# A change to a kernel

A Trainium2 kernel in Tile. Each change is traced through the code before it is run; then its result is given, and at the end why.

## The inputs

From the reference program:

~~~python
D_MODEL = 1024
BATCH = 1
SEQ = 1024
DEPTH = 1
GRID_W = 64
CTX_LEN = 256
HEAD_DIM = 64
A_HEADS = 8
A_KV_HEADS = 2
A_WINDOW = 128
A_BLOCK = 128
B_HEADS = 8
NA_MAX_KH = 8
NA_KW = 16
NA_ROW_BLOCK = 2
A_WIDTH = A_HEADS * HEAD_DIM
A_KV_WIDTH = A_KV_HEADS * HEAD_DIM
B_WIDTH = B_HEADS * HEAD_DIM
MIX_WIDTH = A_WIDTH + B_WIDTH
IN_COLS = A_WIDTH + 2 * A_KV_WIDTH + 3 * B_WIDTH
FFN_HIDDEN = -(-8 * D_MODEL // (3 * 256)) * 256
N_MOD = 6
ROPE_BASE = 10000.0
EPS = 1e-6
kernel_name = "hybrid_window_neighbourhood_dit_block"
_drawn_inputs = setup_inputs
def setup_inputs(seed: int = 0) -> dict:
    key = jax.random.key(seed)
    ks = jax.random.split(key, 24)
    nrm = lambda k, shape: jax.random.normal(k, shape, dtype=jnp.float32)
    gain = lambda k, shape: 1.0 + 0.05 * nrm(k, shape)
    D = D_MODEL
    return {
        "x": nrm(ks[0], (BATCH, SEQ, D)),
        "c": nrm(ks[1], (BATCH, D)),
        "ctx": nrm(ks[2], (BATCH, CTX_LEN, D)),
        "c_ctx": nrm(ks[3], (D,)),
        "w_mod": nrm(ks[4], (DEPTH, D, N_MOD * D)) * (0.5 * D ** -0.5),
        "b_mod": 0.01 * nrm(ks[5], (DEPTH, N_MOD * D)),
        "norm1_g": gain(ks[6], (DEPTH, D)),
        "w_in": nrm(ks[7], (DEPTH, D, IN_COLS)) * D ** -0.5,
        "qn_a": gain(ks[8], (DEPTH, HEAD_DIM)),
        "kn_a": gain(ks[9], (DEPTH, HEAD_DIM)),
        "sink_a": 0.5 * nrm(ks[10], (DEPTH, A_HEADS)),
        "qn_b": gain(ks[11], (DEPTH, HEAD_DIM)),
        "kn_b": gain(ks[12], (DEPTH, HEAD_DIM)),
        "rpb_b": 0.1 * nrm(ks[13], (DEPTH, B_HEADS, 2 * NA_MAX_KH - 1, 2 * NA_KW - 1)),
        "on_a": gain(ks[14], (DEPTH, A_WIDTH)),
        "on_b": gain(ks[15], (DEPTH, B_WIDTH)),
        "w_out": nrm(ks[16], (DEPTH, MIX_WIDTH, D)) * MIX_WIDTH ** -0.5,
        "norm2_g": gain(ks[17], (DEPTH, D)),
        "w_gate": nrm(ks[18], (DEPTH, D, FFN_HIDDEN)) * D ** -0.5,
        "w_up": nrm(ks[19], (DEPTH, D, FFN_HIDDEN)) * D ** -0.5,
        "w_down": nrm(ks[20], (DEPTH, FFN_HIDDEN, D)) * FFN_HIDDEN ** -0.5,
    }
def setup_inputs(seed=0):
    import zlib
    import numpy as np
    out = dict(_drawn_inputs(seed))
    spreads = {}
    factors = {'b_mod': 3.014,
     'norm1_g': 5.676,
     'qn_a': 8.0,
     'kn_a': 8.0,
     'sink_a': 8.0,
     'qn_b': 8.0,
     'kn_b': 8.0,
     'rpb_b': 8.0,
     'on_a': 5.265,
     'on_b': 5.311,
     'norm2_g': 3.735}
    for name, (base, spread) in spreads.items():
        noise = np.random.default_rng([zlib.crc32(name.encode()), seed]).standard_normal(out[name].shape)
        drawn = base * np.exp(spread * noise) if base else spread * noise
        out[name] = __import__('jax').numpy.asarray(drawn.astype(out[name].dtype))
    for name, factor in factors.items():
        out[name] = (out[name] * factor).astype(out[name].dtype)
    return out
~~~

## The kernel

This version passes the check below. Parts that the changes do not touch are left out, as marked.

~~~python
import concourse.bass as bass
import concourse.tile as tile
from concourse import mybir
import numpy as np
F32 = mybir.dt.float32
F32R = mybir.dt.float32r
AF = mybir.ActivationFunctionType
ALU = mybir.AluOpType
AX = mybir.AxisListType
PSUM = bass.MemoryType.PSUM
DRAM = bass.MemoryType.DRAM
D = 1024
SEQ = 1024
CTX = 256
HD = 64
EPS = 1e-6
HID = 2816
NJ = HID // 128
# ... lines 19 to 22 left out
NA = 2
# ... lines 24 to 28 left out
UR = 13
US = 13
RW = 3
RL = 5
WMB = 3
MU = 2
LAG = 1
EQ = 6
# ... lines 37 to 43 stand in the diff
    return ap.bitcast(F32)
def block(tc, d, out, dbg=None):
    nc = tc.nc
    V, S, G, T = nc.vector, nc.scalar, nc.gpsimd, nc.tensor
    dbg = dbg or {}
    load = nc.sync.dma_start
    def dump(name, ap):
        if name in dbg:
            load(dbg[name], ap)
    def pool(name, bufs=1, space=None, side=None):
        kw = {}
        if space is not None:
            kw["space"] = space
        if side is not None:
            kw["side"] = side
        return tc.alloc_tile_pool(name=name, bufs=bufs, reuse_waits="tile", **kw)
    cons = pool("cons")
    ident = cons.tile([128, 128], F32, name="ident")
# ... lines 62 to 66 left out
    col = cons.tile([128, 72], F32, name="col")
    sil = cons.tile([128, 16], F32, name="sil")
    a1 = cons.tile([128, 8, 2], F32, name="a1")
    sh1 = cons.tile([128, 8, 2], F32, name="sh1")
# ... lines 71 to 86 left out
    g2_d = dram.tile([1, D], F32, name="g2_d")
    xn_d = dram.tile([SEQ, D], F32, name="xn_d")
    h2_d = dram.tile([8, 128, SEQ], F32, name="h2_d")
    f_d = dram.tile([NJ, 128, SEQ], F32, name="f_d")
    def rstd_of(p, ss, n, k, name):
        r = p.tile([128, k], F32, name=name, bufs=2)
        G.tensor_scalar(r, ss, 1.0 / n, EPS, ALU.mult, ALU.add)
        G.tensor_tensor(r, r, mhalf[:, :k], op=ALU.pow)
        return r
    def split(hi, lo, src, hi_eng, lo_eng):
        if hi_eng is S:
            S.activation(hi, src, AF.Copy)
        else:
            hi_eng.tensor_copy(hi, src)
# ... lines 101 to 107 stand in the diff
    KTa = keep.tile([128, 2, SEQ + CTX], F32R, name="KTa")
# ... lines 109 to 115 stand in the diff
        if tag == "i":
            return ps1.tile([128, 512], F32, name="pg", tag="g", bufs=4)
        if tag != "s":
            return pbank("pg", "g")
        if "t" in spare:
            return spare.pop("t")[:, 512:]
        spare["t"] = psA.tile([128, 1024], F32, name="pg", tag="s", bufs=2)
# ... lines 123 to 129 stand in the diff
    pcol = misc("pcol")
    T.transpose(pcol[:, :72], vrow, ident[:72, :72])
    V.tensor_copy(col, pcol[:, :72])
    S.activation(sil, col[:, 0:16], AF.Silu)
    bsc = cons.tile([128, 8], F32, name="bsc")
    V.tensor_scalar(bsc, col[:, 24:32], 1.0, None, ALU.add)
    silw = wk.tile([128, 8, 32], F32, name="silw", bufs=1)
    V.memset(silw, 0.0)
# ... lines 138 to 157 stand in the diff
                    "(k p) c -> p k c", p=128))
            w.append(wt)
        pr = misc("pr")
        for k in range(8):
            g = 32 * (k % 4)
            T.matmul(pr[g:g + 32, :256], silw[:, k], w[k // 4][:, k % 4].rearrange("p t c -> p (t c)"),
                     start=k < 4, stop=k >= 4)
        rows = g1[:, (dd % 4) * 256:(dd % 4) * 256 + 256].rearrange("p (t c) -> p t c", t=2)
        S.activation(rows.rearrange("p t c -> p (t c)"), pr[:, :256], AF.Copy)
        for t in range(2):
            T.matmul(pr[:, 256 + 2 * t:258 + 2 * t], rows[:, t], sel, start=True, stop=True)
        V.tensor_scalar(sh1[:, dd], pr[:, 256:258], col[:, 16 + dd:17 + dd], None, ALU.add)
        V.tensor_scalar(a1[:, dd], pr[:, 258:260], bsc[:, dd:dd + 1], col[:, 48 + dd:49 + dd],
                        ALU.add, ALU.mult)
# ... lines 172 to 189 stand in the diff
        hi = wp.tile([128, 512], F32R, name="whi", bufs=nw)
        lo = wp.tile([128, 512], F32R, name="wlo", bufs=nw)
        split(hi[:, :n], lo[:, :n], raw[:, :n], S, lo_eng)
        return hi, lo
# ... lines 194 to 229 stand in the diff
    dump("hTh", f(hTh))
# ... lines 231 to 241 stand in the diff
        V.tensor_copy(gw[:, :, 1], gv[:, :, 0])
        for j in range(2):
            V.tensor_tensor(ropet[:, 2 * j], ropet[:, 2 * j],
                            gain[:, j:j + 1].to_broadcast([128, 8, HD]), op=ALU.mult)
            V.tensor_tensor(ropet[:, 2 * j + 1], ropet[:, 2 * j + 1],
                            gsw[:, j:j + 1].to_broadcast([128, 8, HD]), op=ALU.mult)
        tb.update(ropet=ropet, gain=gain)
    waiting = []
    def store(dst, src, lag=2):
        waiting.append((dst, src))
# ... lines 252 to 259 left out
    def headnorm(ps, nh, p):
# ... lines 261 to 270 left out
        V.tensor_tensor(q3, q3, r.unsqueeze(2).to_broadcast([128, nh, HD]), op=ALU.mult)
        return qc
    def rope(qn, nh, m, j, p):
        n = nh * HD
        qv = qn[:, :n].rearrange("p (h e) -> p h e", e=HD)
        t1 = p.tile([128, 512], F32, name="t1", tag="w3")
        t2 = p.tile([128, 512], F32, name="t2", tag="w1")
        G.tensor_tensor(t1[:, :n].rearrange("p (h e) -> p h e", e=HD), qv,
                        tb["ropet"][:, 2 * j, m:m + 1].to_broadcast([128, nh, HD]), op=ALU.mult)
        q4 = qn[:, :n].rearrange("p (h s q) -> p h s q", s=4, q=16)
        t4 = t2[:, :n].rearrange("p (h s q) -> p h s q", s=4, q=16)
        r4 = tb["ropet"][:, 2 * j + 1, m].rearrange("p (s q) -> p s q", q=16)
        for s in range(4):
            V.tensor_tensor(t4[:, :, s], q4[:, :, s ^ 1],
# ... lines 285 to 291 stand in the diff
        (V if m % 2 else G).tensor_tensor(q3, q3, gkb[:, 0:1].to_broadcast([128, 8, HD]), op=ALU.mult)
# ... lines 293 to 311 stand in the diff
        S.activation(Va[:, m].rearrange("p g e -> p (g e)"), pg[:, 128:256], AF.Copy)
        qn = headnorm(pg[:, :128], 2, ip)
        if m < 8:
            kr = rope(qn, 2, m, 1, ip)
        else:
            kr = ip.tile([128, 512], F32, name="t1", tag="w3")
            V.tensor_tensor(kr[:, :128].rearrange("p (h e) -> p h e", e=HD),
                            qn[:, :128].rearrange("p (h e) -> p h e", e=HD),
                            tb["gain"][:, 1:2].to_broadcast([128, 2, HD]), op=ALU.mult)
        kk = ip.tile([128, 2, 2, HD], F32R, name="kk", bufs=1)
        kr3 = kr[:, :128].rearrange("p (h e) -> p h e", e=HD)
        V.tensor_copy(kk[:, :, 0], kr3)
        V.tensor_tensor(kk[:, :, 1], kr3, f(kk[:, :, 0]), op=ALU.subtract)
        pt = ps1.tile([128, 512], F32, name="ptx", tag="tr", bufs=2)
# ... lines 326 to 345 left out
    ws = wsplit(wl, RL, 8, 0, 512)
    for m in range(8):
        pg = gemm(m, ws, 512, "i")
# ... lines 349 to 352 left out
            qt[m - EQ] = a_q(0, m - EQ, ps1.tile([128, 512], F32, name="ptx", tag="tr", bufs=2))
# ... lines 354 to 359 left out
    wi = pool("wi2", side="right")
# ... lines 361 to 369 left out
    at = pool("at", bufs=2)
# ... lines 371 to 390 left out
    def a_front(i, g, Ps, QT):
        QTh, QTl = QT
        b0, nl, lo_o, cx_o, s0, m0, blocks = geo(i)
# ... lines 394 to 411 left out
        V.tensor_tensor(den, den, es, op=ALU.add)
# ... lines 413 to 416 left out
    def a_back(i, g, Ps):
# ... lines 418 to 421 left out
        for b, kb in enumerate(blocks):
            pt = pbank("pt")
# ... lines 424 to 446 left out
    def q_b(m, tag):
        pg = gemm(m, wsq, 512, tag)
# ... lines 449 to 459 left out
    def b_kv(hp_):
        KT = []
        for h in range(2):
            KTh = (ktp if hp_ > 1 else atb).tile([128, SEQ + CTX], F32R, name=f"KTb{hp_}{h}", bufs=1)
            for j0 in range(0, 10, 5):
                kk = atb.tile([128, 5, 128], F32, name="kkb", bufs=KKB)
                load(kk, kb_d[j0 * 128:(j0 + 5) * 128, 2 * hp_ + h].rearrange(
                    "(j p) a e -> p j (a e)", p=128))
                for j1, nj in ((0, 4), (4, 1)):
                    pt = pbank("pt")
# ... lines 470 to 476 stand in the diff
        qd = atb.tile([128, 2, 2, 2, HD], F32, name="qdb", bufs=QDB)
        for R in range(2):
            load(qd[:, R], qb_d[R * 512:(R + 1) * 512].rearrange("(r c) h a e -> r c (h a e)", c=64)[
                :, 16 * C:16 * C + 16, hp_ * 256:hp_ * 256 + 256])
        pt = pbank("pt")
        for R in range(2):
            for h in range(2):
                T.transpose(pt[:, (2 * R + h) * 128:(2 * R + h + 1) * 128],
                            qd[:, R, h].rearrange("p a e -> p (a e)"), ident)
        QTh = atb.tile([128, 4, 128], F32R, name="QThb", bufs=QB)
        QTl = atb.tile([128, 4, 128], F32R, name="QTlb", bufs=QB)
        split(QTh.rearrange("p h c -> p (h c)"), QTl.rearrange("p h c -> p (h c)"), pt, S, V)
# ... lines 489 to 503 left out
    def b_front(hp_, C, Ps, QT, bias):
# ... lines 505 to 508 left out
        for R in range(2):
            r0 = 4 * R
            for h in range(2):
# ... lines 512 to 515 left out
                if R == 0:
                    s = scores([(256, kc, 256), (512, kl, 384)], QTh[:, j], QTl[:, j])
                    s0, m0 = 256, 384
                else:
                    s = scores([(128, kl, 384), (512, kc, 256)], QTh[:, j], QTl[:, j])
                    s0, m0 = 128, 0
# ... lines 522 to 531 left out
    def b_back(hp_, C, Ps, vp):
        po = psA.tile([128, 512], F32, name="pO", tag="o", bufs=1)
        order = [(1, 3, 0), (2, 4, 1), (4, 0, 3), (5, 1, 4), (0, 2, None), (3, None, 2)]
        for n_, (rg, x0, x1) in enumerate(order):
            if n_ < 5:
                if n_ == 4:
                    x1 = order[5][2]
                pt = pbank("pt")
# ... lines 540 to 575 left out
    wsv = None
    def fill(u):
        nonlocal wsv
        if u < 6:
            q_b(2 + u, "g")
            if u == 5:
                wsv = wsplit(wi, RW, 8, 1792, 512)
        elif u < 14:
            v_b(u - 6, wsv, "g")
    def mod_steps():
        for ch in (2, 3, 4, 5, 0, 1):
            acc = g1[:, (ch % 2) * 512:(ch % 2) * 512 + 512]
# ... lines 588 to 664 left out
    def bank():
        if psT is None:
            return pbank("pg", "g")
        return psT.tile([128, 512], F32, name="pf", tag="pf", bufs=8)
    def bank_t():
        if psT is None:
            return pbank("pt")
        return bank()
    def load_wo(grp):
        ws = []
        for c in range(4):
            raw = op.tile([128, D], F32, name="woraw", tag="xt", bufs=XTB)
            if grp == 0:
                load(raw[0:64], d["w_out"][c * 64:c * 64 + 64])
# ... lines 679 to 685 stand in the diff
        return ws
    def in_base(src):
        base = op.tile([128, D], F32, name="xt", bufs=XTB)
        load(base, src)
        return base
    def out_proj(o, ws, r, base, dst, nb=1, add=G):
        hi = op.tile([128, 4, 128], F32R, name="oh", bufs=nb)
        lo = op.tile([128, 4, 128], F32R, name="ol", bufs=nb)
        split(hi, lo, o, V, V)
        for ch in range(2):
            pg = bank()
# ... lines 697 to 733 left out
        S.activation(sq, xa, AF.Square, accum_out=ss)
# ... lines 735 to 737 left out
    def out_b2(t, sq):
        for half in range(2):
            pt = bank_t()
# ... lines 741 to 743 left out
            hf = op.tile([128, 4, 128], F32, name="hf2", bufs=2)
            for c in range(4):
# ... lines 746 to 749 left out
                else:
                    S.activation(hf[:, c], pt[:, c * 128:(c + 1) * 128], AF.Identity,
                                 scale=a2[:, q:q + 1], bias=sh2[:, q:q + 1])
# ... lines 753 to 791 left out
    fw = pool("fw", side="right")
# ... lines 793 to 798 left out
    B = {}
    for nm_ in ("11", "21"):
        B[nm_] = [f1a.tile([128, 4, 512], F32R, name=f"B{nm_}{x}") for x in "hl"]
# ... lines 802 to 807 left out
    for q in range(8):
        x = h2_in(q, 0)
        hi, lo = B["21" if q >= 4 else "11"]
        split(hi[:, q % 4], lo[:, q % 4], x, S, G if q % 2 else V)
    def fcomb(x, y, op_):
        t = fw.tile([128, 4, 128], F32, name="fs", bufs=4)
        G.tensor_tensor(t, x, y, op=op_)
        return t
    def fhl(x):
        t = fw.tile([128, 2, 4, 128], F32R, name="fwhl", bufs=8)
        split(t[:, 0], t[:, 1], x, S, V)
        return t
    def ffn_w(w, jp, early):
        raws = []
        for c in range(2):
            raw = fw.tile([128, 4, 256], F32, name="fraw", bufs=3)
# ... lines 824 to 850 left out
    def ev(name, tag="e", bufs=8):
        return fw.tile([128, 512], F32, name=name, tag=tag, bufs=bufs)
    FW = (d["w_gate"], d["w_up"])
    def mm(pf, P, n, first):
        for k in range(4):
            prod(pf, P, n, k, first, True)
    def ahead(jp):
        res = []
        for w in FW:
            P = {}
            for n, c in ((1, 0), (2, 1)):
                raw = fw.tile([128, 4, 128], F32, name="fah", tag="fs", bufs=4)
                load(raw, w[c * 512:(c + 1) * 512, jp * 256:jp * 256 + 128].rearrange(
                    "(k p) c -> p k c", p=128))
                P[n] = fhl(raw)
            pb = bank()
            mm(pb, P, 1, True)
            p1 = ev("p1")
# ... lines 869 to 875 stand in the diff
            res.append((p1, s0))
        load(f_d[2 * jp, :, 0:512], s0)
        return res
    def mod_g2():
        for half in range(2):
            c0 = 5 * D + half * 512
            for k in range(8):
                w = fw.tile([128, 512], F32, name="gw", tag="fs", bufs=4)
                load(w, wm[k * 128:(k + 1) * 128, c0:c0 + 512])
                if k == 0:
                    V.tensor_scalar(acc2, w, sil2[:, 0:1], None, ALU.mult)
                else:
                    V.scalar_tensor_tensor(acc2, w, sil2[:, k:k + 1], acc2, ALU.mult, ALU.add)
                yield
            pm = bank()
            T.matmul(pm, ones2, acc2, start=True, stop=True)
            bb = ev("gb")
            load(bb, d["b_mod"][:, c0:c0 + 512].to_broadcast([128, 512]))
# ... lines 894 to 904 stand in the diff
                if n == 1 and early:
                    p1 = early[which][0]
                    continue
                pb[n] = bank()
                mm(pb[n], P, n, True)
                if n == 1:
                    p1 = ev("p1")
                    S.activation(p1, pb[1], AF.Copy)
                elif n == 5:
                    p5 = ev("p5")
                    S.activation(p5, pb[5], AF.Copy)
                elif n == 7:
                    V.tensor_tensor(p5, pb[7], p5, op=ALU.add)
                else:
                    V.tensor_tensor(p1, pb[6], p1, op=ALU.add)
            u2, v = p1, p5
            for n, o in ((2, 1), (3, 5), (4, 7)):
                if n == 2 and early:
# ... lines 923 to 929 stand in the diff
                V.tensor_tensor(s[2], pb[7], u2, op=ALU.add)
                G.tensor_tensor(s[3], u2, v, op=ALU.add)
                for x in s[1:]:
                    S.activation(x, x, AF.Silu)
                gate = s
            else:
                if not early:
                    V.tensor_tensor(gate[0], pb[1], gate[0], op=ALU.mult)
                G.tensor_tensor(v, u2, v, op=ALU.add)
                G.tensor_tensor(gate[3], v, gate[3], op=ALU.mult)
                for n, o in ((5, 1), (7, 2)):
# ... lines 941 to 949 stand in the diff
        if j == 0:
            out_b2(*late[0])
            out_b2(*late[1])
    op.release()
    wop.release()
    ob.release()
    cons.release()
# ... lines 957 to 966 stand in the diff
            return t
# ... lines 968 to 1019 stand in the diff
            for i, ((ah, al), (bh, bl)) in enumerate(ops):
                l = slice(t * 128, t * 128 + 128)
                e = last and i == len(ops) - 1
                T.matmul(pds[t], ah[:, l], bh, start=first and i == 0, stop=False,
# ... lines 1024 to 1039 stand in the diff
            load(rows(out[0], m)[:, :, (c % 2) * 512:(c % 2) * 512 + 512], acc[c, t])
        def add(pds, cs, done=False):
            for t in range(4):
                V.tensor_tensor(acc[cs, t], pds[t], acc[cs, t], op=ALU.add)
# ... lines 1044 to 1062 stand in the diff
                S.activation(u2[t], pa[t], AF.Copy)
            else:
                V.tensor_tensor(u2[t], pa[t], u2[t], op=ALU.add)
# ... lines 1066 to 1082 stand in the diff
    fw.release()
    psT.release()
    dram.release()
def _rope_const():
    t = np.arange(SEQ)
    inv = (1.0 / (np.float32(10000.0) ** (np.arange(16, dtype=np.float32) / np.float32(16)))).astype(np.float32)
    cs, sn = [], []
    for pos in (t // 64, t % 64):
        ang = pos.astype(np.float32)[:, None] * inv[None, :]
        c, s = np.cos(ang), np.sin(ang)
        cs += [c, c]
        sn += [-s, s]
# ... lines 1095 to 1101 stand in the diff
def _mask_const():
    q = np.arange(128)[:, None]
    j = np.arange(384)[None, :]
    m = np.where(np.abs(j - 128 - q) <= 128, 0.0, NEG).astype(np.float32)
    z = np.zeros((128, 256), np.float32)
    return np.concatenate([z, m, z], 1)
def _bias_index():
    idx = np.full((3, 128, 1024), 466, np.int64)
    qr, qc = np.divmod(np.arange(128), 16)
# ... lines 1111 to 1160 left out
~~~

## The check

Each version is built for the chip and then run in the instruction-level simulator with its race detector on. The run must end, and the outputs must be finite and agree with the reference within bounds. A version can fail by a data race, a semaphore race, a deadlock, NaN or inf, wrong values, a read of memory that it has not written, or a refusal by the build. The simulator fills memory that was never written with NaN and refuses most reads of bytes that still belong to an earlier tile. Tile gives a tile its slot at its first write; tiles of one tag take their slots in the order in which the code first writes them, while other ready work may be reordered; a deadlock over slots is found when the kernel is built. The race detector takes semaphore waits and drains, with what follows from them, as order. Queue order serves between TensorE's matmuls and transposes, except in the row-tile case below; on another engine it does not order a compute instruction's write after an earlier compute instruction's read, whatever the distance. It also counts as data races, when nothing orders them, two engines on one PSUM bank and 32-partition quadrant, reads included; two matmuls from different row tiles of one tiling mode into one bank and quadrant; and two Pool instructions in which different Q7 cores both read or both write the same 16 partitions, the cores being counted from each operand's start partition. A wait on an engine's compute instruction covers its earlier compute instructions. Most reads of SBUF or PSUM bytes last written under another tensor's name are refused, padding included.

## Change 1, to the kernel above

~~~diff
--- before.py
+++ after.py
@@ -37,7 +37,20 @@
 KLB = 1
 XTB = 4
 FR = 1
-DS = 3
+GS = 1
+XB = 8
+HLB = 17
+XTE = (0, 2)
+SGB = 5
+TEN = "GVV"
+KTE = (1,)
+WOE = ()
+WOG = ()
+MV = 5
+MR = 7
+XO = (0, 1, 10, 2, 3, 11, 12, 13, 14, 4, 15, 5, 16, 6, 17, 7, 8, 9)
+DS = (1, 3, 3, 3)
+DC0 = 2
 DLO = 14
 DLG = (4, 9, 13)
 def f(ap):
@@ -101,7 +114,11 @@
         lo_eng.tensor_tensor(lo, src, f(hi), op=ALU.subtract)
     hp = pool("h", side="right")
     hTh = hp.tile([128, 8, SEQ], F32R, name="hTh")
-    hTl = hp.tile([128, 8, SEQ], F32R, name="hTl")
+    hl = {}
+    def low(p, k, dt, name):
+        if p < 2:
+            return hp.tile([128, 512], dt, name=name, tag="hl", bufs=HLB)
+        return hcp.tile([128, CTX], dt, name=name, tag="hcl", bufs=9)
     ip = pool("ip", bufs=2, side="right")
     wi = pool("wi0", side="right")
     keep = pool("keep")
@@ -109,7 +126,6 @@
     Va = keep.tile([128, 10, 2, 64], F32, name="Va")
     hcp = pool("hc")
     hcTh = hcp.tile([128, 8, CTX], F32R, name="hcTh")
-    hcTl = hcp.tile([128, 8, CTX], F32R, name="hcTl")
     ps1 = pool("ps1", space=PSUM)
     spare = {}
     def gtile(tag):
@@ -123,7 +139,6 @@
         return spare["t"][:, :512]
     def misc(name):
         return ps1.tile([128, 512], F32, name=name, tag="misc", bufs=2)
-    xp = pool("xp", side="right")
     wk = pool("wk0", bufs=3, side="right")
     vrow = wk.tile([72, 128], F32, name="vrow", bufs=1)
     load(vrow, d["vecs"])
@@ -138,20 +153,33 @@
     V.tensor_copy(silw[:, :, 0:2], sil.rearrange("p (s k) -> p k s", s=2))
     sel = wk.tile([128, 2], F32, name="sel", bufs=1)
     load(sel, d["sel"])
-    xts = []
+    xT = {}
     def load_x(i):
-        xt = xp.tile([128, D], F32, name=f"x{i}", tag="x", bufs=5)
+        xt = wk.tile([128, D], F32, name=f"x{i}", tag="in", bufs=XB)
         load(xt, d["x"][i * 128:(i + 1) * 128] if i < 8 else d["ctx"][(i - 8) * 128:(i - 7) * 128])
-        xts.append(xt)
         ss = wk.tile([128, 1], F32, name="ss")
         S.activation(sr, xt, AF.Square, accum_out=ss)
         r = rstd_of(wk, ss, D, 1, "rx")
         V.tensor_scalar(xt, xt, r, None, ALU.mult)
+        p, m = divmod(i, 4)
+        if m == 0:
+            xT[p] = [low(p, k, F32, f"xT{p}{k}") for k in range(8)]
+        for half in range(2):
+            pt = ps1.tile([128, 512], F32, name="ptx", tag="tr", bufs=2)
+            for c in range(4):
+                T.transpose(pt[:, c * 128:(c + 1) * 128],
+                            xt[:, (4 * half + c) * 128:(4 * half + c + 1) * 128], ident)
+            for c in range(4):
+                dst = xT[p][4 * half + c][:, m * 128:m * 128 + 128]
+                if c in XTE:
+                    V.tensor_copy(dst, pt[:, c * 128:(c + 1) * 128])
+                else:
+                    S.activation(dst, pt[:, c * 128:(c + 1) * 128], AF.Copy)
     wm = d["w_mod"]
     def mods(dd):
         w = []
         for kk in range(2):
-            wt = wk.tile([128, 4, 2, 128], F32, name="wm1", bufs=WMB)
+            wt = wk.tile([128, 4, 2, 128], F32, name="wm1", tag="in", bufs=XB)
             for t in range(2):
                 c0 = t * D + dd * 128
                 load(wt[:, :, t], wm[kk * 512:(kk + 1) * 512, c0:c0 + 128].rearrange(
@@ -172,18 +200,12 @@
     def hpart(dd, part):
         n = 512 if part < 2 else 256
         lc = 0 if part < 2 else 1
-        pt = ps1.tile([128, 512], F32, name="ptx", tag="tr", bufs=2)
-        for m in range(n // 128):
-            T.transpose(pt[:, m * 128:(m + 1) * 128],
-                        xts[part * 4 + m][:, dd * 128:(dd + 1) * 128], ident)
+        hi = hTh[:, dd, part * 512:part * 512 + 512] if part < 2 else hcTh[:, dd]
         hf = wk.tile([128, 512], F32, name="hf", bufs=2)
-        V.tensor_scalar(hf[:, :n], pt[:, :n], a1[:, dd, lc:lc + 1], sh1[:, dd, lc:lc + 1],
+        V.tensor_scalar(hf[:, :n], xT[part][dd], a1[:, dd, lc:lc + 1], sh1[:, dd, lc:lc + 1],
                         ALU.mult, ALU.add)
-        if part < 2:
-            hi, lo = (t_[:, dd, part * 512:part * 512 + 512] for t_ in (hTh, hTl))
-        else:
-            hi, lo = hcTh[:, dd], hcTl[:, dd]
-        split(hi, lo, hf[:, :n], S, V if dd % 2 else G)
+        hl[part, dd] = low(part, dd, F32R, f"hl{part}{dd}")
+        split(hi, hl[part, dd], hf[:, :n], S, V if dd % 2 else G)
     def wsplit_k(wp, nr, nw, c0, n, k, lo_eng):
         raw = wi.tile([128, 512], F32, name="wraw", bufs=nr)
         load(raw[:, :n], d["w_in"][k * 128:(k + 1) * 128, c0:c0 + n])
@@ -194,36 +216,39 @@
     def wsplit(wp, nr, nw, c0, n):
         return [wsplit_k(wp, nr, nw, c0, n, k, V if k % 2 else G) for k in range(8)]
     def lhs(m):
-        if m < 8:
-            return hTh, hTl, m * 128
-        return hcTh, hcTl, (m - 8) * 128
+        return (hTh, m * 128) if m < 8 else (hcTh, (m - 8) * 128)
     def gemm_k(pg, m, k, w, n):
-        xh, xl, o = lhs(m)
+        xh, o = lhs(m)
         l = xh[:, k, o:o + 128]
         T.matmul(pg[:, :n], l, w[0][:, :n], start=k == 0, stop=False)
         T.matmul(pg[:, :n], l, w[1][:, :n], start=False, stop=False)
-        T.matmul(pg[:, :n], xl[:, k, o:o + 128], w[0][:, :n], start=False, stop=k == 7)
+        T.matmul(pg[:, :n], hl[m // 4, k][:, m % 4 * 128:m % 4 * 128 + 128], w[0][:, :n], start=False, stop=k == 7)
     def gemm(m, ws, n, tag):
         pg = gtile(tag)
         for k in range(8):
             gemm_k(pg, m, k, ws[k], n)
         return pg
+    def h_kb(dd):
+        ws.append(wsplit_k(wi, RL, 8, 1280, 512, dd, V))
+        hpart(dd, 0)
+        for m in range(NF):
+            gemm_k(pgs[m], m, dd, ws[dd], 512)
     gkb = cons.tile([128, 2, HD], F32, name="gkb")
     for j, nm in enumerate(("qn_b", "kn_b")):
         load(gkb[:, j], d[nm].to_broadcast([128, HD]))
     V.scalar_tensor_tensor(gkb[:, 0], gkb[:, 0], 0.125, gkb[:, 1], ALU.mult, ALU.mult)
     NF = 4
-    load_x(0), load_x(1), load_x(2), load_x(3)
     ws = []
     pgs = [gtile("i") for _ in range(NF)]
-    for dd in range(8):
-        mods(dd)
-        ws.append(wsplit_k(wi, RL, 8, 1280, 512, dd, V))
-        hpart(dd, 0)
-        for m in range(NF):
-            gemm_k(pgs[m], m, dd, ws[dd], 512)
-        if dd >= 2:
-            load_x(2 + dd)
+    for c in XO:
+        if c < 10:
+            load_x(c)
+            if c == 3:
+                h_kb(0)
+            continue
+        mods(c - 10)
+        if c > 10:
+            h_kb(c - 10)
     for part in (1, 2):
         for dd in range(8):
             hpart(dd, part)
@@ -231,11 +256,12 @@
     tb = {}
     def rope_tables(ipc):
         ropet = ipc.tile([128, 4, 8, HD], F32, name="ropet")
-        load(ropet, d["rope"].rearrange("f (i p) d -> p f i d", p=128))
+        load(ropet, d["rope"])
         gain = ipc.tile([128, 2, HD], F32, name="gain")
         for j, nm in enumerate(("qn_a", "kn_a")):
             load(gain[:, j], d[nm].to_broadcast([128, HD]))
-        gsw = ipc.tile([128, 2, HD], F32, name="gsw")
+        gsw = ip.tile([128, 512], F32, name="gsw", tag="w1")[:, :2 * HD].rearrange(
+            "p (g e) -> p g e", g=2)
         gv = gain[:, 0:2].rearrange("p g (b s q) -> p (g b) s q", b=2, s=2)
         gw = gsw.rearrange("p g (b s q) -> p (g b) s q", b=2, s=2)
         V.tensor_copy(gw[:, :, 0], gv[:, :, 1])
@@ -285,7 +311,14 @@
                             r4[:, s:s + 1].to_broadcast([128, nh, 16]), op=ALU.mult)
         V.tensor_tensor(t1[:, :n], t1[:, :n], t2[:, :n], op=ALU.add)
         return t1
+    wk.release()
+    ipc = pool("ipc", side="right")
+    wl = pool("wl", side="right")
     for m in range(10):
+        if m == MV:
+            wsv = wsplit(wl, RL, 8, 1792, 512)
+        if m == MR:
+            rope_tables(ipc)
         pg = pgs[m] if m < NF else gemm(m, ws, 512, "i")
         qn = headnorm(pg, 8, ip)
         q3 = qn.rearrange("p (h e) -> p h e", e=HD)
@@ -293,19 +326,13 @@
         khl = wi.tile([128, 8, 2, HD], F32R, name="khl", bufs=KLB)
         split(khl[:, :, 0], khl[:, :, 1], q3, S, V)
         store(kb_d[m * 128:(m + 1) * 128], f(khl), LAG)
-    wk.release()
-    xp.release()
-    ipc = pool("ipc", side="right")
-    rope_tables(ipc)
-    wl = pool("wl", side="right")
     def v_b(m, ws, tag):
         pg = gemm(m, ws, 512, tag)
         vv = ip.tile([128, 512], F32, name="vv", tag="w3")
         S.activation(vv, pg, AF.Copy)
         store(vb_d[m * 128:(m + 1) * 128], vv, LAG if tag == "i" else 0)
-    ws = wsplit(wl, RL, 8, 1792, 512)
     for m in (8, 9):
-        v_b(m, ws, "i")
+        v_b(m, wsv, "i")
     ws = wsplit(wi, RL, 8, 512, 256)
     for m in (8, 9, 0, 1, 2, 3, 4, 5, 6, 7):
         pg = gemm(m, ws, 256, "i")
@@ -470,7 +497,10 @@
                     for j in range(nj):
                         T.transpose(pt[:, j * 128:(j + 1) * 128], kk[:, j1 + j], ident)
                     o = (j0 + j1) * 128
-                    V.tensor_copy(KTh[:, o:o + nj * 128], pt[:, :nj * 128])
+                    if (j0 > 0) + 2 * (j1 > 0) in KTE:
+                        S.activation(KTh[:, o:o + nj * 128], pt[:, :nj * 128], AF.Copy)
+                    else:
+                        V.tensor_copy(KTh[:, o:o + nj * 128], pt[:, :nj * 128])
             KT.append(KTh)
         kvs[hp_] = KT
     def b_q(hp_, C):
@@ -679,7 +709,13 @@
                 load(raw[64:128], d["w_out"][256 + c * 64:256 + c * 64 + 64])
             else:
                 load(raw, d["w_out"][512 + c * 128:512 + (c + 1) * 128])
-            V.tensor_scalar(raw, raw, col[:, 64 + 4 * grp + c:65 + 4 * grp + c], None, ALU.mult)
+            r = col[:, 64 + 4 * grp + c:65 + 4 * grp + c]
+            if c in WOE:
+                S.activation(raw, raw, AF.Copy, scale=r)
+            elif c in WOG:
+                G.tensor_scalar(raw, raw, r, 1.0, ALU.mult, ALU.mult)
+            else:
+                V.tensor_scalar(raw, raw, r, None, ALU.mult)
             hl = wop.tile([128, 2, D], F32R, name="wo", bufs=4)
             split(hl[:, 0], hl[:, 1], raw, S, V if c % 2 else G)
             ws.append(hl)
@@ -869,7 +905,7 @@
             S.activation(p1, pb, AF.Copy)
             mm(pb, P, 2, False)
             if not res:
-                s0 = ev("sg", "sg", 5)
+                s0 = ev("sg", "sg", SGB)
                 S.activation(s0, pb, AF.Silu)
             else:
                 V.tensor_tensor(s0, pb, s0, op=ALU.mult)
@@ -894,11 +930,58 @@
             V.tensor_tensor(bb, pm, bb, op=ALU.add)
             load(g2_d[:, half * 512:half * 512 + 512], bb[0:1])
     g2_steps = mod_g2()
+    nhl = [3]
+    def dhl():
+        i = nhl[0] % 15
+        nhl[0] += 1
+        if i < 11:
+            t = fw.tile([128, 2, 512], F32R, name="dhl", tag="fraw" if i < 3 else "fwhl",
+                        bufs=3 if i < 3 else 8)
+            return t[:, 0], t[:, 1]
+        return [fw.tile([128, 512], F32R, name="dhe", tag="e", bufs=8) for _ in range(2)]
+    def dop(x):
+        i = nhl[0]
+        hi, lo = dhl()
+        split(hi, lo, x, S, G if i % DLO in DLG else V)
+        return hi, lo
+    def dcomb(x, y, op_, t=None):
+        if t is None:
+            t = fw.tile([128, 512], F32, name="dt", tag="fs", bufs=4)
+        (V if first[0] and next(turn) % DC0 else G).tensor_tensor(t, x, y, op=op_)
+        return t
+    first = [True]
+    turn = iter(range(1000))
+    def raw_in(a, b, k):
+        load(b, d["w_down"][k * 128:(k + 1) * 128].rearrange("p (c n) -> p c n", c=2))
+        if isinstance(a, list):
+            for c in range(2):
+                load(a[c], f_d[k, :, c * 512:c * 512 + 512])
+        else:
+            load(a, f_d[k].rearrange("p (c n) -> p c n", c=2))
+            a = a[:, 0], a[:, 1]
+        V.tensor_tensor(b, b, g2, op=ALU.mult)
+        return a, (b[:, 0], b[:, 1])
+    def raws(pairs):
+        res = [[raw_in(draw(), draw(), 2 * j + r) for j in pairs] for r in range(2)]
+        return [(x[0], y[0], x[1], y[1]) for x, y in zip(*res)]
+    def pair0():
+        w = [fw.tile([128, 2, 512], F32, name="dr0", tag="fraw", bufs=3) for _ in range(3)]
+        a2_ = [fw.tile([128, 512], F32, name="da0", tag="fs", bufs=4) for _ in range(2)]
+        g2_in()
+        x, y = raw_in(w[0], w[1], 0), raw_in(a2_, w[2], 1)
+        r = x[0], y[0], x[1], y[1]
+        return r, (dop(r[0][0]), dop(r[2][0]))
+    g2 = fw.tile([128, 2, 512], F32, name="g2", tag="g2", bufs=1)
+    def g2_in():
+        load(g2.rearrange("p c n -> p (c n)"), g2_d.to_broadcast([128, D]))
     def group(jp, early=None):
+        p0 = None
         gate = []
         for which, w in enumerate(FW):
             P = ffn_w(w, jp, early)
-            if jp >= 2:
+            if jp == NJ // 2 - 1 and which:
+                p0 = pair0()
+            if jp >= GS:
                 next(g2_steps, None)
             pb = {}
             for n in (1, 5, 7, 6):
@@ -923,7 +1006,7 @@
                     continue
                 mm(pb[o], P, n, False)
             if which == 0:
-                s = [early[0][1] if early else ev("sg", "sg", 5)] + [ev("sg", "sg", 5) for _ in range(3)]
+                s = [early[0][1] if early else ev("sg", "sg", SGB)] + [ev("sg", "sg", SGB) for _ in range(3)]
                 if not early:
                     S.activation(s[0], pb[1], AF.Silu)
                 V.tensor_tensor(s[1], pb[5], u2, op=ALU.add)
@@ -941,9 +1024,8 @@
                     c = ev("uc")
                     V.tensor_tensor(c, pb[n], u2, op=ALU.add)
                     G.tensor_tensor(gate[o], c, gate[o], op=ALU.mult)
-        for o in range(1 if early else 0, 4):
-            r, c = divmod(o, 2)
-            load(f_d[2 * jp + r, :, c * 512:(c + 1) * 512], gate[o])
+        return [(f_d[2 * jp + o // 2, :, o % 2 * 512:o % 2 * 512 + 512], gate[o])
+                for o in range(1 if early else 0, 4)], p0
     early = []
     for j in range(NA):
         early.append(ahead(j))
@@ -957,10 +1039,12 @@
     f1b = pool("f1b")
     for nm_ in ("T1", "T3", "T2", "22", "T4"):
         B[nm_] = [f1b.tile([128, 4, 512], F32R, name=f"B{nm_}{x}") for x in "hl"]
+    E = {"V": V, "G": G}
+    TE = [E[x] for x in TEN]
     for k in range(4):
         b11, b12, b21, b22 = (h2_in(k + 4 * r, c) for r in range(2) for c in range(2))
         def comb(name, x, y, eng, eng2=V):
-            t = ev(name, "sg", 5)
+            t = ev(name, "sg", SGB)
             eng.tensor_tensor(t, x, y, op=ALU.subtract)
             hi, lo = B[name]
             split(hi[:, k], lo[:, k], t, S, eng2)
@@ -968,52 +1052,23 @@
         t1 = comb("T1", b12, b11, V)
         comb("T3", b22, b12, V)
         t2 = comb("T2", b22, t1, V)
-        split(B["22"][0][:, k], B["22"][1][:, k], b22, S, G)
-        comb("T4", b21, t2, G, G)
+        split(B["22"][0][:, k], B["22"][1][:, k], b22, S, TE[0])
+        comb("T4", b21, t2, TE[1], TE[2])
     for jp in range(NJ // 2):
-        group(jp, early[jp] if jp < NA else None)
+        fs, p0 = group(jp, early[jp] if jp < NA else None)
+        if jp < NJ // 2 - 1:
+            for x in fs:
+                load(*x)
     f1b.release()
     f1a.release()
     dn = pool("dn")
     dr = pool("dr", side="right")
     nraw = [0]
     def draw():
-        i = nraw[0] // 6 % 3
+        i = nraw[0] % 18
         nraw[0] += 1
-        return (dr if i == 2 else dn).tile([128, 2, 512], F32, name="draw", tag=f"d{i}", bufs=6)
-    nhl = [0]
-    def dhl():
-        i = nhl[0] % 15
-        nhl[0] += 1
-        if i < 11:
-            t = fw.tile([128, 2, 512], F32R, name="dhl", tag="fraw" if i < 3 else "fwhl",
-                        bufs=3 if i < 3 else 8)
-            return t[:, 0], t[:, 1]
-        return [fw.tile([128, 512], F32R, name="dhe", tag="e", bufs=8) for _ in range(2)]
-    def dop(x):
-        i = nhl[0]
-        hi, lo = dhl()
-        split(hi, lo, x, S, G if i % DLO in DLG else V)
-        return hi, lo
-    def dcomb(x, y, op_, t=None):
-        if t is None:
-            t = fw.tile([128, 512], F32, name="dt", tag="fs", bufs=4)
-        G.tensor_tensor(t, x, y, op=op_)
-        return t
-    def raws(pairs):
-        res = []
-        for r in range(2):
-            for j in pairs:
-                k = 2 * j + r
-                a, b = draw(), draw()
-                load(b, d["w_down"][k * 128:(k + 1) * 128].rearrange("p (c n) -> p c n", c=2))
-                load(a, f_d[k].rearrange("p (c n) -> p c n", c=2))
-                V.tensor_tensor(b, b, g2, op=ALU.mult)
-                res.append((a, b))
-        n = len(pairs)
-        return [(res[i][0], res[n + i][0], res[i][1], res[n + i][1]) for i in range(n)]
-    g2 = fw.tile([128, 2, 512], F32, name="g2", tag="acc4", bufs=1)
-    load(g2.rearrange("p c n -> p (c n)"), g2_d.to_broadcast([128, D]))
+        p, t, n = ((dr, 0, 4), (dn, 1, 8), (dn, 2, 4), (dr, 3, 2))[(i >= 4) + (i >= 12) + (i >= 16)]
+        return p.tile([128, 2, 512], F32, name="draw", tag=f"d{t}", bufs=n)
     acc, u2 = {}, {}
     def dprod(pds, ops, first, last):
         for t in range(4):
@@ -1024,16 +1079,13 @@
                          skip_group_check=True)
                 T.matmul(pds[t], ah[:, l], bl, start=False, stop=False, skip_group_check=True)
                 T.matmul(pds[t], al[:, l], bh, start=False, stop=True, skip_group_check=True)
-    SEG = [range(i, min(i + DS, NJ // 2)) for i in range(0, NJ // 2, DS)]
+    SEG = [range(1 + sum(DS[:i]), 1 + sum(DS[:i + 1])) for i in range(len(DS))]
     for si, pairs in enumerate(SEG):
         rw = raws(pairs)
-        if not acc:
-            for c in (0, 3, 2, 1):
-                for t in range(4):
-                    x = (dr if c == 1 else dn).tile([128, 512], F32, name=f"acc{c}{t}", bufs=1)
-                    m = (c // 2) * 4 + t
-                    load(x, xn_d[m * 128:(m + 1) * 128, (c % 2) * 512:(c % 2) * 512 + 512])
-                    acc[c, t] = x
+        ops = []
+        if si == 0:
+            rw.insert(0, p0[0])
+            ops.append(p0[1])
         end = si == len(SEG) - 1
         def out_c(c, t):
             m = (c // 2) * 4 + t
@@ -1044,19 +1096,29 @@
                 if done and end:
                     out_c(cs, t)
         pa = [bank() for _ in range(4)]
-        dprod(pa, [(dop(a1_[:, 0]), dop(b1_[:, 0])) for a1_, a2_, b1_, b2_ in rw], True, True)
+        ops += [(dop(a1_[0]), dop(b1_[0])) for a1_, a2_, b1_, b2_ in rw[len(ops):]]
+        dprod(pa, ops, True, True)
+        if not acc:
+            for c in (0, 3, 2, 1):
+                for t in range(4):
+                    x = (dr if c == 1 else dn).tile([128, 512], F32, name=f"acc{c}{t}", bufs=1)
+                    m = (c // 2) * 4 + t
+                    load(x, xn_d[m * 128:(m + 1) * 128, (c % 2) * 512:(c % 2) * 512 + 512])
+                    acc[c, t] = x
+            for x in fs:
+                load(*x)
         add(pa, 0)
         pb = [bank() for _ in range(4)]
-        dprod(pb, [(dop(dcomb(a1_[:, 0], a1_[:, 1], ALU.subtract)),
-                    dop(dcomb(b2_[:, 1], b1_[:, 1], ALU.subtract)))
+        dprod(pb, [(dop(dcomb(a1_[0], a1_[1], ALU.subtract)),
+                    dop(dcomb(b2_[1], b1_[1], ALU.subtract)))
                    for a1_, a2_, b1_, b2_ in rw], True, True)
         add(pb, 3)
         for a1_, a2_, b1_, b2_ in rw:
-            dcomb(a1_[:, 1], a2_[:, 1], ALU.add, a1_[:, 1])
-            dcomb(a1_[:, 1], a1_[:, 0], ALU.subtract, a1_[:, 0])
-            dcomb(b1_[:, 1], b1_[:, 0], ALU.subtract, b1_[:, 1])
-            dcomb(b2_[:, 1], b1_[:, 1], ALU.subtract, b1_[:, 0])
-        dprod(pa, [(dop(a1_[:, 0]), dop(b1_[:, 0])) for a1_, a2_, b1_, b2_ in rw], False, True)
+            dcomb(a1_[1], a2_[1], ALU.add, a1_[1])
+            dcomb(a1_[1], a1_[0], ALU.subtract, a1_[0])
+            dcomb(b1_[1], b1_[0], ALU.subtract, b1_[1])
+            dcomb(b2_[1], b1_[1], ALU.subtract, b1_[0])
+        dprod(pa, [(dop(a1_[0]), dop(b1_[0])) for a1_, a2_, b1_, b2_ in rw], False, True)
         for t in range(4):
             if si == 0:
                 u2[t] = dr.tile([128, 512], F32, name=f"u2{t}", bufs=1)
@@ -1066,17 +1128,18 @@
             if end:
                 for c in (2, 3, 1):
                     G.tensor_tensor(acc[c, t], acc[c, t], u2[t], op=ALU.add)
-        dprod(pb, [(dop(a2_[:, 1]), dop(dcomb(b2_[:, 0], b1_[:, 0], ALU.subtract)))
+        dprod(pb, [(dop(a2_[1]), dop(dcomb(b2_[0], b1_[0], ALU.subtract)))
                    for a1_, a2_, b1_, b2_ in rw], False, True)
         add(pb, 2, True)
         pa = [bank() for _ in range(4)]
-        dprod(pa, [(dop(a1_[:, 1]), dop(b1_[:, 1])) for a1_, a2_, b1_, b2_ in rw], True, True)
+        dprod(pa, [(dop(a1_[1]), dop(b1_[1])) for a1_, a2_, b1_, b2_ in rw], True, True)
         add(pa, 3, True)
-        dprod(pa, [(dop(dcomb(a2_[:, 0], a1_[:, 0], ALU.subtract)), dop(b2_[:, 1]))
+        dprod(pa, [(dop(dcomb(a2_[0], a1_[0], ALU.subtract)), dop(b2_[1]))
                    for a1_, a2_, b1_, b2_ in rw], False, True)
         add(pa, 1, True)
+        first[0] = False
         pb = [bank() for _ in range(4)]
-        dprod(pb, [(dop(a2_[:, 0]), dop(b2_[:, 0])) for a1_, a2_, b1_, b2_ in rw], True, True)
+        dprod(pb, [(dop(a2_[0]), dop(b2_[0])) for a1_, a2_, b1_, b2_ in rw], True, True)
         add(pb, 0, True)
     dr.release()
     dn.release()
@@ -1095,7 +1158,8 @@
     c = np.concatenate(cs, 1).astype(np.float32)
     s = np.concatenate(sn, 1).astype(np.float32)
     e = np.float32(0.125)
-    return np.ascontiguousarray(np.stack([c * e, s * e, c, s]))
+    t = np.stack([c * e, s * e, c, s]).reshape(4, 8, 128, HD)
+    return np.ascontiguousarray(t.transpose(2, 0, 1, 3))
 def _sel_const():
     p = np.arange(128)[:, None] % 32
     return (p == np.arange(2)[None, :]).astype(np.float32)
~~~

### Trace

1. The hunks, in order.
- Constants: `DS` becomes a tuple; `XO`, `HLB`, `XB`, `MV`, `MR`, `GS` and others are added.
- `hTl` and `hcTl` become tagged tiles "hl" (17 of 2 KiB) and "hcl" (9 of 1 KiB). `xp` goes away; x and `w_mod` tiles share "in" (8 of 4 KiB).
- `load_x` transposes at once into `xT`; `hpart` reads `xT`.
- `gemm_k` reads `hl[m // 4, k]`; `h_kb` and the `XO` loop replace the dd loop.
- The rope table gets a host layout; `gsw` moves to `ip` tag "w1".
- `wk` is released earlier; `wsv` and the rope tables are built inside the K loop.
- `b_kv` evacuates some pieces on ScalarE; `load_wo` gets empty options.
- The FFN tail: `dhl`, `dop`, `dcomb` and `raws` move up, `pair0` is added, `g2` gets its own tag, the last group's stores are deferred, and the segments become 1+1, 3, 3, 3 pairs.

2. "hl" slots: do 32 tiles fit 17 slots in first-write order? `load_x(0)` writes xT00 to xT07 (8). `h_kb(0)` at `c == 3` and 11 to 14 write hl00 to hl04 (13). `load_x(4)` writes eight xT1 tiles: four take fresh slots, four need released ones, and `hpart` 0 to 4 have already read xT00 to xT04 earlier in the code. Live afterwards: 3 + 5 + 8 = 16. hl05 takes the 17th and frees xT05; 06 and 07 repeat this. At the end 8 hl0 and 8 xT1 are live; each `hpart(dd, 1)` takes one slot and frees one. "hcl": 8 xT2 plus one makes 9. No wait points forward in the code.

3. Are the bytes complete before they are read? `xT[0]` columns 0 to 511 come from `load_x` 0 to 3, all before `h_kb(0)`. `xT[2]` is [128, 256], filled by m = 0, 1, matching `hf[:, :256]`. For `gemm_k` with m = 9, `hl[2, k]` columns 128 to 255 lie inside 256. `XO` names 0 to 17 once each, and `mods(0)` (entry 10) precedes `h_kb(0)`. `start=k == 0` is still the first matmul of each group, since `h_kb` goes 0 to 7. `h_kb` appends to the `ws` bound just before the loop.

4. `load_x` reads one PSUM tile with two engines: c in (0, 2) on VectorE, c = 1, 3 on ScalarE. The Trainium skill's PSUM page says that reads by two engines on one bank and quadrant collide even at disjoint columns. Tile orders any same-bank pair of two engines within a tensor, so the four evacuations are serialized. The transposes before them are on TensorE, same tensor, same treatment. Does anything bypass that tracking? The lines carry no critical section. Closed.

5. "in" ring: x tiles [128, 1024] and `wm1` [128, 4, 2, 128] are both 4 KiB. Each is consumed inside its own call, so eight slots recycle with no forward dependence. Space: `xp` 20 KiB plus three `wm1` of 4 KiB equals the new 32 KiB. "hl" costs 34 KiB against 32, "hcl" 9 against 8, and `gsw` leaves `ipc`. The phase totals need lines that are left out.

6. Early `wk.release()`: does a later line use `wk`? `headnorm`, `rope` and `khl` use `ip` and `wi`; `wsplit(wl, ...)` takes raws from `wi`. The right-side stack is hp, ip, wi0, wk, so wk is on top and `ipc`, `wl` follow. `wsv` is held in `wl` while the K weights `ws` stay in `wi`; the loop keeps passing `ws`, and `v_b(m, wsv, "i")` takes the other. The reuse of `wl` by columns 0 to 511 comes after those gemms. `KLB = 1` with a lagged store is old; the store depends only on its own khl and may be scheduled ahead of the added raw loads.

7. Rope: the host array reshapes (4, 1024, 64) to (4, 8, 128, 64), then transposes to (128, 4, 8, 64). Element [p, f, i, d] is row i*128+p, as the old rearrange gave. The declaration of `d["rope"]` is left out. `gsw` is 128 columns of a [128, 512] tile; both copies fill both halves of every pair before `gsw[:, j:j+1]` is read. It takes one of the "w1" slots and is freed after the multiplies.

8. `b_kv`: indices 0 and 2 have j0 = 0, index 1 has j0 = 5, j1 = 0, so that piece goes to ScalarE with an F32R output, the form `split` already uses on that engine. `WOE` and `WOG` are empty, so `load_wo` is unchanged. T4 on VectorE has SBUF operands of 128 partitions, all starting at 0.

9. `g2_d` before `pair0`? `mod_g2` yields 16 times, so the 17th `next` ends it. With `GS = 1` there are two calls per jp: jp = 1 to 8 give 16, and jp = 9, which = 0, is the 17th. `pair0` runs at jp = 10, which = 1, after both stores to `g2_d`. Its reads of `f_d[0]` and `f_d[1]` follow group 0's stores, and `ahead(0)` stored the first half of `f_d[0]`. `g2` has a tag of its own, so it cannot wait on `acc2` for a slot; that costs at most 4 KiB, in a total that left-out lines complete.

10. `pair0` slots: three "fraw" tiles take the whole ring, after the last `ffn_w`, so the raws in it are already read. Two "fs" tiles leave two for `dt`. Its two `dop` calls use i = 3, 4, tag "fwhl". The weight tiles of the current P may hold most of that ring, but their matmuls wait on nothing written after `pair0` in that ring. Closed.

11. Does "fraw" deadlock in segment 0? Its dops run i = 3 to 6, 7 to 10, 11 to 14; the fourth product set has i = 0, 1, 2 (fraw) and 3. The ring is held by w[0] (a1), w[1] (b1) and w[2] (b2), whose last readers come later in the code. Can those readers run first?
- w[1]: the fourth set's `dcomb` and the fifth's `dop(b1_[1])` at i = 5. "fwhl" entries 3 to 10 of the second round reuse slots that the first two product sets free, so this runs and frees a slot for i = 0.
- w[0]: `dop(a1_[1])` at i = 4, and the sixth set's `dcomb(a2_[0], a1_[0])`, which needs a "fs" slot. Pair 1's `dt` of the fourth set frees one through i = 3. So w[0] frees for i = 1.
- w[2]: `dop(b2_[1])` at i = 9 and `dop(b2_[0])` at i = 13, tag "e", whose slots the third set frees.
None of these waits on the fourth set's matmuls. Only ready work on other tags is moved ahead, which is allowed, so no cycle exists.

12. Segments: the ranges are [1], [2–4], [5–7], [8–10], with pair 0 inserted in the first. Draw indices 0–3 go to dr (4), 4–11 to dn (8), 12–15 to dn (4), 16–17 to dr (2): 18 slots, 72 KiB as before, and the modulus 18 matches. `raws` zips r = 0 with r = 1 into (a1, a2, b1, b2), the old order. `rw[len(ops):]` skips pair 0, whose operands were made before any in-place `dcomb`. `acc` is loaded before `add(pa, 0)`.

13. The deferred `fs` store f_d rows 20 and 21 during segment 0; pair 10 is read in segment 3, later in code, and the DRAM tile is tracked. Their "sg" sources are not reallocated after group 10. `next(turn) % 2` only chooses VectorE or GpSimd; every operand is in SBUF. PSUM banks, `start` flags and the `u2` copy at `si == 0` follow the old sequence.

14. Nothing fails on the printed lines. The riskiest new access is the "fraw" write in segment 0 under the live `pair0` tiles; step 11 closes it by readers on "fwhl", "fs" and "e". What remains is space in left-out pools and that reordering. The forecast is a pass, with a slot deadlock as the likeliest alternative.

Verdict before the run: it passes the check (chance of passing: 80 in 100).

### Result

The version passed the check.

## Why change 1 passed

A near version deadlocked:

~~~text
DeadlockException: Deadlock detected!
Tile dhl_10848 (needed by I-10849, InstActivation from kernel.py::100) is waiting for a slot of tag 'fraw' of pool 'fw' (bufs=3); all of that tag's slots are held by dr0_10516, dr0_10517, dr0_10518.
Tile draw_11196 (needed by I-11197, InstDMACopy from kernel.py::921) is waiting for a slot of tag 'd0' of pool 'dr' (bufs=4); all of that tag's slots are held by draw_10646, draw_10647, draw_10651, draw_10652.
Tile draw_12172 (needed by I-12173, InstDMACopy from kernel.py::921) is waiting for a slot of tag 'd3' of pool 'dr' (bufs=2); all of that tag's slots are held by draw_11190, draw_11191.
[cut]
~~~

From that version to this one (the hunks that bear on the fault; 19 others are left out):

~~~diff
--- before.py
+++ after.py
@@ -39,5 +39,16 @@
 FR = 1
 GS = 1
-DS = (2,3,3,2)
+XB = 8
+HLB = 17
+XTE = (0, 2)
+SGB = 5
+TEN = "GVV"
+KTE = (1,)
+WOE = ()
+WOG = ()
+MV = 5
+MR = 7
+XO = (0, 1, 10, 2, 3, 11, 12, 13, 14, 4, 15, 5, 16, 6, 17, 7, 8, 9)
+DS = (1, 3, 3, 3)
 DC0 = 2
 DLO = 14
~~~

The easiest place to break is the "fraw" ring in segment 0: `pair0` fills all three slots with w[0] (a1), w[1] (b1) and w[2] (b2), and the `dhl` indices 0 to 2 want those slots back. `DS = (1, 3, 3, 3)` keeps it right. With two pairs the product sets take indices 3–6, 7–10, 11–14, and index 0 arrives only in the fourth set, whose index 0 reads a2 from "fs". The later readers of w[1] are the fourth set's `dcomb` and index 5, of w[0] index 4 and a `dcomb` with index 8, of w[2] that same fourth-set `dcomb` and indices 9 and 13. Their slots come free after the first three sets, so the ring drains.

The near version's `DS = (2,3,3,2)` gives three pairs: sets 3–8, 9–14, then 0–5. Index 0 now falls in the third set, `dop(a1_[0])`, which itself reads w[0]; index 1 reads w[1], behind index 0 in the tag. The last reader of w[2], `dop(b2_[0])` at index 10 of set seven, needs a "fwhl" slot after sets three, four and six have taken theirs; set three's matmuls wait for index 0, and set six's come behind set five's in the same PSUM tiles, which need "fraw" slots too. The message agrees: a `dhl` written by an InstActivation waits for 'fraw', held by three `dr0` tiles. The rule, slots in code order per tag, is the check's; the cycle comes from the code.

On a chip. No chip run of this version is shown, and a pass in the simulator leaves that open.

The trace in hindsight. The forecast was right. Step 11 decided it: its indices 3 to 6, 7 to 10, 11 to 14 and then 0 to 3 recount correctly, as do readers 4, 5, 9 and 13. Recounts that agree: 16 live "hl" tiles of 17, 34 against 32 KiB, the 17th `next` at jp = 9, and 18 draws of 4 KiB. The result settles the doubts left open in steps 5, 9 and 14: space in pools whose lines are left out, and a slot deadlock. Steps 5, 7 and 9 rested partly on left-out lines (phase totals, the declaration of `d["rope"]`, the tag of `acc2`).

To carry over. When tiles held across a phase fill a tag that a rotating allocator also draws from, count the rotation index for the chosen segment sizes and check that every reader of the held tiles can get its own slot before the first wrap into that tag completes.
